# A change to a kernel

A Trainium2 kernel in raw Bass. Each change is traced through the code before it is run; then its result is given, and at the end why.

## The inputs

From the reference program:

~~~python
D_MODEL = 2048
BATCH = 1
SEQ = 256
DEPTH = 1
DEC_BATCH = 8
DEC_SEQ = 4
PAST_LEN = 2048
PAGE_SIZE = 128
MIX_A = D_MODEL // 2
MIX_B = D_MODEL - MIX_A
A_HEAD = 64
A_HEADS = MIX_A // A_HEAD
A_DECAY_RANK = 64
A_ICL_RANK = 64
A_GATE_RANK = 128
A_GN_EPS = A_HEAD * 1e-5
B_HEADS = 4
B_DV = MIX_B // B_HEADS
B_DQK = B_DV // 2
B_CONV = 4
B_CHUNK = 64
PEER_HEADS = 8
PEER_NKEYS = 128
PEER_NEXP = PEER_NKEYS * PEER_NKEYS
PEER_DKEY = 256
PEER_TOPK = 16
PEER_BLOCK = 128
NORM_EPS = 1e-6
A_SHIFT_COLS = 3 * MIX_A + A_DECAY_RANK + A_ICL_RANK + A_GATE_RANK
B_QK_COLS = 2 * B_HEADS * B_DQK
B_REST_COLS = 2 * MIX_B + 2 * B_HEADS
N_IN = A_SHIFT_COLS + B_QK_COLS + B_REST_COLS
A_SPLITS = (MIX_A, 2 * MIX_A, 3 * MIX_A, 3 * MIX_A + A_DECAY_RANK, 3 * MIX_A + A_DECAY_RANK + A_ICL_RANK)
B_SPLITS = (MIX_B, 2 * MIX_B, 2 * MIX_B + B_HEADS)
kernel_name = 'hybrid_rwkv7_mlstm_peer_step'
~~~

The reference program's inputs, by name, type and shape:

~~~text
x_prompt: float32 [1, 256, 2048]
x_sample: float32 [8, 4, 2048]
c_prompt: float32 [1, 2048]
c_sample: float32 [8, 2048]
state_rwkv_shift: float32 [1, 8, 3328]
state_rwkv_wkv: float32 [1, 8, 16, 64, 64]
state_mlstm_conv: float32 [1, 8, 3, 1024]
state_mlstm_C: float32 [1, 8, 4, 128, 256]
state_mlstm_n: float32 [1, 8, 4, 128]
state_mlstm_m: float32 [1, 8, 4]
w_ada: float32 [1, 2048, 12288]
b_ada: float32 [1, 12288]
norm_mix_g: float32 [1, 2048]
w_in: float32 [1, 2048, 6408]
a_mu: float32 [1, 3328]
a_w0: float32 [1, 1024]
a_w2: float32 [1, 64, 1024]
a_a0: float32 [1, 1024]
a_a2: float32 [1, 64, 1024]
a_g2: float32 [1, 128, 1024]
a_kk: float32 [1, 1024]
a_ka: float32 [1, 1024]
a_rk: float32 [1, 16, 64]
a_lnw: float32 [1, 1024]
a_lnb: float32 [1, 1024]
b_conv_w: float32 [1, 4, 1024]
b_conv_b: float32 [1, 1024]
b_ig_bias: float32 [1, 4]
b_fg_bias: float32 [1, 4]
b_norm_g: float32 [1, 1024]
w_out: float32 [1, 2048, 2048]
norm_ffn_g: float32 [1, 2048]
peer_wq: float32 [1, 2048, 2048]
peer_keys: float32 [1, 2, 8, 128, 128]
peer_u: float32 [1, 16384, 2048]
peer_v: float32 [1, 16384, 2048]
w_ada_final: float32 [2048, 4096]
b_ada_final: float32 [4096]
norm_final_g: float32 [2048]
~~~

## The kernel

This version passes the check below. Parts that the changes do not touch are left out, as marked.

~~~python
import math
from contextlib import ExitStack
import numpy as np
import concourse.bass as bass
from concourse import mybir
F32 = mybir.dt.float32
F32R = mybir.dt.float32r
U32 = mybir.dt.uint32
ALU = mybir.AluOpType
ACT = mybir.ActivationFunctionType
AX = mybir.AxisListType
P = 128
D = 2048
KT = D // P
TP, NB, TS = 256, 8, 4
SM = NB * TS
N = TP + SM
NS = NB + 1
# ... lines 19 to 49 left out
M_MODS = M_CST0 + CST0_N
# ... lines 51 to 62 left out
QUARTER = NK // 4
# ... lines 64 to 66 left out
M_ACTS = M_H2HI + KT * N
# ... lines 68 to 76 left out
M_TMP = M_HOT + 3 * HOT_TOKENS * 2 * NK
# ... lines 78 to 80 left out
def constants():
# ... lines 82 to 93 left out
    same = (s // TS == t // TS)[:SM, :SM]
# ... lines 95 to 104 left out
    same = s // TS == t // TS
# ... lines 106 to 108 left out
    put(c1, CST1, "seq", s // TS == np.arange(NB)[None, :])
    n = np.arange(N)
    starts = ((n >= TP) & ((n - TP) % TS == 0)) | (n == 0)
# ... lines 112 to 127 left out
    put(c1, CST1, "quad", (i % SM)[:, None] // TS == 4 * np.arange(2)[None, :] + (i // SM)[:, None])
    put(c1, CST1, "seqcol", np.broadcast_to(np.repeat(np.eye(NB), TS, axis=1), (P, NB, SM)))
# ... lines 130 to 133 left out
    def link(self, ins):
        self.n = self.n + 1
        ins.then_inc(self.sem, 1)
        self.eng.wait_ge(self.sem, self.n)
def build(nc, T):
    ctx = ExitStack()
    with ctx:
        kept = ctx.enter_context(nc.sbuf_tensor("kept", [P, M_BASE], F32))
        staged = ctx.enter_context(nc.sbuf_tensor("staged", [P, ARENA - M_BASE], F32))
        ps = [ctx.enter_context(nc.psum_tensor(f"bank{i}", [P, 512], F32)) for i in range(8)]
        sems = {}
        def S(name):
            if name not in sems:
                sems[name] = ctx.enter_context(nc.semaphore(name))
            return sems[name]
# ... lines 149 to 164 left out
        def over(v, axis, n):
            v = v.unsqueeze(axis)
            return v.broadcast_to([n if i == axis else d for i, d in enumerate(v.shape)])
        ident, ones, iota = cst0("ident"), cst0("ones"), cst0("iota")
        blk = cst1("blk")
        mods = words(M_MODS, 8, KT, NS)
        SH_A, SC_A, G_A, SH_C, SC_C, G_C, SH_F, SC_F = range(8)
# ... lines 172 to 315 left out
        xo = x1
        ysq = words(M_ACTS, KT, N)
        yn = words(M_ACTS + KT * N, KT, N)
        rms3 = words(M_ACTS + 2 * KT * N, 2, N)
        gain3 = words(M_ACTS + 2 * KT * N + 2 * N, KT, NS)
        xs3 = words(M_TMP, SM)
# ... lines 322 to 336 left out
        wg_at = za + MT * N
        wg_hi, wg_lo = parts("wg_hi", wg_at, KT, 36), parts("wg_lo", wg_at + KT * 36, KT, 36)
        y_hi, y_lo = parts("y_hi", m_yhi, KT, N), parts("y_lo", M_YMIX, KT, N)
        hi_out = [parts("hi_out0", m_hi_out, D), parts("hi_out1", m2, D)]
        assert m2 + D <= M_X1 and m_yhi + KT * N <= m2
        h2_hi, h2_lo = parts("h2_hi", M_H2HI, KT, N), parts("h2_lo", M_H2, KT, N)
        act_hi, act_lo = parts("act_hi", M_VACT, 2, 2, N), parts("act_lo", M_VACT + 4 * N, 2, 2, N)
        def samp(v):
            names = " ".join("xyz"[:len(v.shape) - 2])
            return v[..., TP:N].rearrange(f"p {names} (b t) -> p {names} b t", t=TS)
        ADA_TILES, Z_TILES = KT, 2 * AT - 2
        n_ada0 = 0
        n_z = n_ada0 + 2 * ADA_TILES
        n_ada1 = n_z + 50
        n_wo = n_ada1 + 4 * ADA_TILES
        n_q = n_wo + KT
        n_p = n_q + KT
        SEG = QUARTER
        segments = [("u", 0), ("u", 1), ("v", 0), ("u", 2), ("v", 1), ("u", 3), ("v", 2), ("v", 3)]
        n_end = n_p + len(segments) * SEG
        landed = [S(f"slot{i}_landed") for i in range(RING_SLOTS)]
        used = S("weights_used")
        def arrived(eng, n, i=0):
            eng.wait_ge(landed[n % RING_SLOTS], (i + (n // RING_SLOTS + 1)) * 16)
        def dense_index(n):
            return n - n_z if n < n_ada1 else n - n_wo + 50
        def acts_split_n(n):
            s = (n - n_p) // SEG
            return SEG * sum(what == "v" for what, _ in segments[:s]) + (n - n_p) % SEG
        def hi_slot(n):
            return hi_front[n % 2] if n < n_ada1 else hi_out[n % 2] if n < n_q else hi_peer[:, n % 2]
# ... lines 368 to 374 stand in the diff
        HI_ORDER = [0, 1, 2, 4] + [kt for b in range(3, KT - 3, 2) for kt in (b, b + 3)] + [13, 15]
        def xn_made(kt):
            return XN_ORDER.index(kt) + 1
        def h2_high(kt):
            at = HI_ORDER.index(kt)
            return HI_BASE["h2"] + at + 1 + (at >= 2)
        HEAD_ORDER = (0, 4, 1, 5, 2, 6, 3, 7)
        def head_bank(f):
            return 2 * (f // 4) + f % 2
        def head_rows(f, n=8):
            return slice(64 + 32 * (f // 4), 64 + 32 * (f // 4) + n)
        PART = [slice(64 * e, 64 * e + 64) for e in range(2)]
        QUAD = [slice(32 * e, 32 * e + 32) for e in range(4)]
        def x_sums(it, level, q):
            return 2 * LEVELS * it + 2 * level + q + 1
        def x_copies(it, level, q):
            return 2 * (LEVELS - 1) * it + 2 * (level - 1) + q + 1
        def t_sums(it, level, q, e):
            last = level == LEVELS - 1
            return (4 * (LEVELS - 2) + 2) * it + 4 * (level - 1) + (q if last else 2 * q + e) + 1
        def t_adds(it, level, q):
            return (4 * (LEVELS - 1) + 2) * it + 4 * level + 2 * q + 2
        T_ADDS = 4 * (LEVELS - 1) + 2
        GRAMS, MASKS, X_SUMS = 8 * PAIRS, LEVELS * PAIRS, 2 * LEVELS * PAIRS
        X_COPIES, T_SUMS = 2 * (LEVELS - 1) * PAIRS, (4 * (LEVELS - 2) + 2) * PAIRS
        ada_order = [SC_A, SH_A, G_A, SH_C, SC_C, G_C, SH_F, SC_F]
        def ada_tile(j, quarter):
            return (n_ada0 + j * KT if j < 2 else n_ada1 + (j - 4) * KT) + 4 * quarter
        def ada_bank(j, quarter):
            return ps[4 + quarter] if j < 2 else ps[6 + quarter % 2]
        def turn_bank(j):
# ... lines 406 to 415 left out
        def _(sp):
            def load(n, src, i=0, wait=True):
                if wait:
                    sp.wait_ge(used, i * RING_SLOTS + (n - RING_SLOTS + 1))
                sp.dma_start(ring[n % RING_SLOTS], src).then_inc(landed[n % RING_SLOTS], 16)
            def ada(j):
                part = ada_order[j]
                w, at = (T["w_ada"], part * D) if part < 6 else (T["w_adaf"], (part - 6) * D)
                for b in range(4):
                    for q in range(4):
                        n = ada_tile(j, b) + q
                        src = w[q * 512:(q + 1) * 512, at + b * 512:at + (b + 1) * 512]
                        if n >= RING_SLOTS:
                            sp.wait_ge(used, n - RING_SLOTS + 1)
                        sp.dma_start(ring[n % RING_SLOTS].rearrange("p (k c) -> p k c", k=4),
                                     src.rearrange("(k p) c -> p k c", p=P)).then_inc(landed[n % RING_SLOTS], 16)
            def tiles(n, src, count, at=0):
                with sp.Fori(0, count // RING_SLOTS) as i:
                    for j in range(RING_SLOTS):
                        load(n + j, src[bass.ds(i * RING_SLOTS + (at + j), 1)].rearrange("o p c -> (o p) c"), i)
            def load_gates(q, i, slot):
                sp.wait_ge(S("gates_applied"), i * 2 + (8 * (q - 1) + slot + 1))
                at = bass.ds(i * (2 * CHUNK * QUARTER) + slot * CHUNK * QUARTER, CHUNK * QUARTER)
                sp.dma_start(gates_in[slot], gates_dram[q - 1][:, at]).then_inc(S(f"gates_in{slot}"), 16)
# ... lines 440 to 442 left out
            def load_early(q, body, i=0):
                at = G_A * D + body * 512
                cols = slice(at, at + 512) if isinstance(i, int) else bass.ds(i * 512 + at, 512)
                if q >= 2 or body or not isinstance(i, int):
                    sp.wait_ge(S("early_used"), i * 4 + (4 * body + q - 1))
                sp.dma_start(early[q % 2].rearrange("p (k c) -> p k c", k=4),
# ... lines 449 to 466 left out
            with sp.Fori(0, 5) as i:
                load_body(4, AT + 4, 0, i=i)
            with sp.Fori(0, 2) as i:
# ... lines 470 to 473 left out
                load_z(48 + j, 24 + j)
            for j in range(2 + EARLY_PARTS, 8):
                ada(j)
            tiles(n_wo, T["w_out"], KT)
            tiles(n_q, T["w_q"], KT)
            v_dram = T["peer_v"].rearrange("(a b) d -> b a d", b=NK)
            for s, (what, q) in enumerate(segments):
                n0 = n_p + s * SEG
                if s == 3:
                    for slot in range(2):
                        sp.wait_ge(S(f"gates_stored{slot}"), 16 * (2 * GATE_BODIES + 1))
                if what == "u" and q < 2:
                    tiles(n0, T["peer_u"], SEG, q * QUARTER)
                elif what == "u":
                    with sp.Fori(0, SEG // 8) as i:
                        for j in range(8):
                            load(n0 + j, T["peer_u"][bass.ds(i * 8 + (q * QUARTER + j), 1)].rearrange("o p c -> (o p) c"),
                                 i * 2)
                            if j % 4 == 3:
                                load_gates(q - 1, i, j // 4)
                else:
                    for half in range(2):
                        with sp.Fori(0, SEG // 16) as i:
                            for j in range(8):
                                n = n0 + half * SEG // 2 + j
                                src = v_dram[bass.ds(i * 16 + (q * QUARTER + 2 * j), 2), :,
                                             half * D // 2:(half + 1) * D // 2]
                                sp.wait_ge(used, i * 8 + (n - RING_SLOTS + 1))
                                sp.dma_start(ring[n % RING_SLOTS].rearrange("p (b d) -> p b d", b=2),
                                             src.rearrange("b a d -> a b d")).then_inc(landed[n % RING_SLOTS], 16)
                                if s == 6 and j % 4 == 3:
# ... lines 505 to 512 stand in the diff
        def _(pool):
            for name, count in (("z_free", 2), ("zq_free", 2), ("zx_free", 2), ("out_free", 2), ("q_free", 2),
                                ("hot_done", 3), ("gelu_done", 4), ("gates_copied", 3), ("gates_stored0", 16),
                                ("gates_stored1", 16), ("g_mul", 3), ("x1_squared", 1), ("gates_applied", 2)):
                pool.sem_inc(S(name), count)
            def store_c(h):
                pool.wait_ge(S("upd_used"), (h + 1) * NS)
                pool.dma_start(T["c_s"][h], cring[:, h % 2]).then_inc(S(f"c_stored{h % 2}"), 16)
                pool.dma_start(T["c_p"][h], c_out[:, h % 2]).then_inc(S(f"cp_stored{h % 2}"), 16)
            def lo(n, i=0):
                for c in range(2):
                    cols = slice(c * D // 2, (c + 1) * D // 2)
                    pool.wait_ge(S("hi_ready"), i * 8 + (2 * dense_index(n) + c + 1))
                    pool.tensor_tensor(ring_lo[:, n % RING_SLOTS, cols], ring[n % RING_SLOTS][:, cols],
                                       hi_slot(n)[:, cols].bitcast(F32), ALU.subtract).then_inc(S("lo_ready"), 1)
            def lo_tiles(n, count):
                with pool.Fori(0, count // RING_SLOTS) as i:
                    for j in range(RING_SLOTS):
                        lo(n + j, i)
            lo_tiles(n_z, 48)
            for j in range(48, 50):
                lo(n_z + j)
            pool.wait_ge(used, n_z + 50)
            for h in range(BH):
                if h >= 2:
                    pool.wait_ge(S(f"c_stored{h % 2}"), 16)
                pool.dma_start(cring[:, h % 2], T["c0"][h]).then_inc(S(f"c_landed{h % 2}"), 16)
                if h >= 1:
                    store_c(h - 1)
                if h == 1:
                    pool.dma_start(T["m_all"], mo).then_inc(S("small_stored"), 16)
# ... lines 544 to 576 left out
            pool.wait_ge(S("rk_taken"), MT)
            pool.tensor_tensor(kf, kf, vf, ALU.mult).then_inc(S("bonus_ready"), 1)
            pool.wait_ge(S("tok_done"), GRAMS + 2)
            pool.tensor_tensor(vm, over(vtok_s2, 2, NB), over(over(cst1("seq"), 1, 4), 3, AHD), ALU.mult).then_inc(S("vm_ready"), 1)
            pool.wait_ge(S("state_step"), CH)
            pool.dma_start(T["wkv_p"], state).then_inc(S("wkv_stored"), 16)
            pool.wait_ge(S("wkv_new"), MT)
            pool.dma_start(T["wkv_s"], wkv_s).then_inc(S("wkv_stored"), 16)
            pool.wait_ge(S("wkv_stored"), 32)
            for j in range(2):
                lo(n_wo + j)
            pool.wait_ge(S("gated"), MT)
            pool.dma_start(x1, T["x"]).then_inc(S("reloaded"), 16)
            pool.dma_start(keys, T["keys"]).then_inc(S("reloaded"), 16)
            def pool_low(kt):
                pool.wait_ge(S("act_hi"), h2_high(kt))
                pool.tensor_tensor(h2_lo[:, kt, 0:TP], h2[:, kt, 0:TP], h2_hi[:, kt, 0:TP].bitcast(F32),
                                   ALU.subtract).then_inc(S("pool_split"), 1)
            for j in range(2, RING_SLOTS):
                lo(n_wo + j)
            lo_tiles(n_wo + RING_SLOTS, KT - RING_SLOTS)
            lo(n_q)
            for kt in H2_POOL:
                h2_kt = h2[:, kt, 0:TP]
                pool.wait_ge(S("xn_ready"), xn_made(kt))
                pool.tensor_scalar(h2_kt, h2_kt, mods[:, SH_C, kt, 0:1], None, ALU.add).then_inc(S("pool_shift"), 1)
                if kt > H2_POOL[0]:
                    pool_low(kt - 2)
            pool_low(H2_POOL[-1])
            for j in range(1, RING_SLOTS):
                lo(n_q + j)
# ... lines 608 to 613 stand in the diff
                                   ).then_inc(S("y_done_pool"), 1)
        @block.tensor
        def _(pe):
            def matmul(out, lhsT, rhs, start=True, stop=True):
                return pe.matmul(out, lhsT, rhs, start=start, stop=stop)
            def turn(out, in_):
                return pe.transpose(out, in_, ident[0:in_.shape[0], 0:in_.shape[0]])
            def norm_sum(sq, first, bank, parts, step=0):
                for kt in range(parts):
                    if kt == 0 or step:
                        pe.wait_ge(S("squares"), first + kt * step)
                    mm = matmul(ps[bank][:, 0:N], ones, sq[:, kt, :], kt == 0, kt == parts - 1)
                mm.then_inc(S("square_sum"), 1)
            def ada_turn(j):
                pe.wait_ge(S("ada_copied"), 4 * (j + 1))
                if j >= 2 + EARLY_PARTS:
                    pe.wait_ge(S("mods_raw"), parts_stored(j - 1))
                for b in range(4):
                    mm = matmul(turn_bank(j)[:, b * 4 * NS:(b + 1) * 4 * NS], adas[:, b * P:(b + 1) * P], cst1("fold"))
                mm.then_inc(S("ada_turned"), 1)
            def ada_step(j, quarter, q):
                nth = 4 * j + quarter
                if q == 0 and j:
                    pe.wait_ge(S("ada_copied"), nth - 3 if j == 1 else nth - 1)
                if q == 0 and j >= 2 + EARLY_PARTS and quarter == 1:
                    pe.wait_ge(S("mods_raw"), parts_stored(j - 1))
                out = ada_bank(j, quarter)
                n = ada_tile(j, quarter) + q
                arrived(pe, n)
                for i in range(4):
                    for g in range(4):
# ... lines 645 to 671 left out
            def dense(n, hi, lo, i, bank, split=None, middle=None):
                w_hi, w_lo = hi_slot(n), ring_lo[:, n % RING_SLOTS]
                rows = [*range(MT, KT), *range(MT)] if split == "y" else [*range(KT)]
                for kt in range(KT):
# ... lines 676 to 680 left out
                    if split == "h2":
                        if kt % 4 == 0:
                            pe.wait_ge(S("act_split"), SPLIT_BASE["h2"] + 1 + sum(t < kt + 4 for t in H2_DVE))
                            pe.wait_ge(S("pool_split"), sum(t < kt + 4 for t in H2_POOL))
# ... lines 685 to 1143 left out
            def u_segment(s, q):
                n0 = n_p + s * SEG
                def u_tile(i, j):
                    pe.wait_ge(S("gelu_done"), i * 4 + (q * SEG + j + 1))
# ... lines 1148 to 1150 left out
                if q == 1:
# ... lines 1152 to 1158 left out
                    with pe.Fori(0, GATE_BODIES) as i:
                        for j in range(4):
                            pe.wait_ge(S("gelu_done"), i * 4 + (q * SEG + 4 + j + 1))
# ... lines 1162 to 1165 left out
                else:
                    with pe.Fori(0, SEG // 4) as i:
# ... lines 1168 to 1177 left out
                for dt, e in turns:
                    if not both and (dt, e) == (0, 1):
                        pe.wait_ge(S("lo_ready"), i * 8 + (2 * dense_index(n) + 2))
                    if first and e == 0 and gelus and dt < 4:
                        pe.wait_ge(S("gelu_done"), gelus + dt + 1)
                    if first and e == 0 and taken is not None:
                        pe.wait_ge(S("out_taken"), taken + (dt + 1))
                    cols = slice((e * 8 + dt) * P, (e * 8 + dt + 1) * P)
                    for x, (w, a) in enumerate(((w_hi, act_hi), (w_hi, act_lo), (w_lo, act_hi))):
                        mm = matmul(ps[dt][:, 0:N], w[:, cols], a[:, slot, e, :], first and e == 0 and x == 0,
                                    last and e == 1 and x == 2)
                    if last and e == 1 and dt < 7:
                        mm.then_inc(S("v_sum"), 1)
                mm.then_inc(used, 1)
            def v_segment(s, q):
                n0 = n_p + s * SEG
                for half in range(2):
                    n = n0 + half * SEG // 2
                    before = 16 * q + 8 * half - 8
                    for j in range(4):
                        v_tile(n + j, 0, j == 0, False, before if before >= 0 else None,
                               min(q + 2, 4) * SEG if j == half == 0 and s < 7 else None)
                    with pe.Fori(1, 3) as i:
                        for j in range(4):
                            v_tile(n + j, i, False, False, None)
                    for j in range(4):
                        v_tile(n + j, 3, False, j == 3, None)
            for s, (what, q) in enumerate(segments):
                if what == "u":
                    u_segment(s, q)
                else:
# ... lines 1209 to 1215 stand in the diff
                mm = matmul(ps[0][:, 0:N], ones, ysq[:, kt, :], False, kt == KT - 1)
            mm.then_inc(S("square_sum"), 1)
        @block.scalar
        def _(act):
            chain = Chain(act, S("act_step"))
            eps = prm("eps", 0)
            def activate(out, in_, func, **kw):
                return act.activation(out, in_, func, **kw)
            def copy(out, in_):
                return act.activation(out, in_, ACT.Copy)
            def root(out, in_, scale, bias):
                return act.activation(out, in_, ACT.Sqrt, bias=bias, scale=scale)
            def norm_root(roots, c, bank):
                act.wait_ge(S("square_sum"), c)
                root(roots[:, 0, :], ps[bank][:, 0:N], 1.0 / D, eps).then_inc(S("norm_root"), 1)
            def ada_take(j, quarter):
                act.wait_ge(used, ada_tile(j, quarter) + 4)
                copy(adas[:, quarter * P:(quarter + 1) * P], ada_bank(j, quarter)[:, 0:P]).then_inc(S("ada_copied"), 1)
            def ada_store(j):
                act.wait_ge(S("ada_turned"), parts_turned(j))
                copy(mods[:, ada_order[j]].rearrange("p k s -> p (k s)"),
                     turn_bank(j)[:, 0:KT * NS]).then_inc(S("mods_raw"), 1)
            pending = [(j, q) for j in range(2 + EARLY_PARTS, 8) for q in range(4)]
            ada_steps = [0]
            def ada_more(count):
                assert ada_places[len(ada_steps) - 1] == count
                ada_steps.append(min(ada_steps[-1] + count, 96 - 16 * EARLY_PARTS))
                while 24 - 4 * EARLY_PARTS - len(pending) < ada_steps[-1] // 4:
                    j, q = pending.pop(0)
                    if q == 0 and j > 2 + EARLY_PARTS:
                        ada_store(j - 1)
                    ada_take(j, q)
            def early_take(i, first):
                act.wait_ge(S("early_used"), i * 4 + 4 * (first + 1))
                act.wait_ge(S("ada_turned"), i + (first + 5))
                copy(early_row, ps[6][:, 0:P]).then_inc(S("ada_copied"), 1)
            def hi(n, i=0):
# ... lines 1253 to 1255 left out
                for c in range(2):
                    cols = slice(c * D // 2, (c + 1) * D // 2)
                    copy(hi_slot(n)[:, cols], ring[n % RING_SLOTS][:, cols]).then_inc(S("hi_ready"), 1)
# ... lines 1259 to 1279 left out
            copy(wg_hi, aux("wg", KT, 36)).then_inc(S("act_hi"), 1)
            for b in range(4):
# ... lines 1282 to 1288 left out
                copy(mods[:, SH_A, kts].rearrange("p k s -> p (k s)"),
                     ps[3][:, b * 4 * NS:(b + 1) * 4 * NS]).then_inc(S("mods_raw"), 1)
                act.wait_ge(S("inputs_ready"), 1 + 2 * b + 1)
                for kt in range(4 * b, 4 * b + 4):
                    activate(h_hi[:, kt, 0:TP], hT[:, kt, 0:TP], ACT.Identity, bias=mods[:, SH_A, kt, 0:1]
                             ).then_inc(S("act_hi"), 1)
                act.wait_ge(S("inputs_ready"), 1 + 2 * b + 2)
                copy(h_hi[:, kts, TP:N], hT[:, kts, TP:N]).then_inc(S("act_hi"), 1)
# ... lines 1297 to 1300 left out
            with act.Fori(0, 2) as i:
                for j in range(4):
# ... lines 1303 to 1307 left out
                    copy(zq[:, j % 2, 3:TP + 3], ps[j % 2][:, 0:TP])
                    copy(zqs[:, j % 2, :, 3:7], ps[j % 2][:, TP:N].rearrange("p (b t) -> p b t", t=TS)).then_inc(S("z_free"), 1)
                    copy(zqs[:, j % 2, :, 0:3],
# ... lines 1311 to 1313 left out
            with act.Fori(0, 2) as i:
                for j in range(4):
# ... lines 1316 to 1319 left out
                    copy(bv[:, bass.ds(i * 4 + j, 1)].rearrange("p o n -> p (o n)"), ps[j % 2][:, 0:N]).then_inc(S("z_free"), 1)
# ... lines 1321 to 1337 left out
            def take_z(i, j, n):
# ... lines 1339 to 1342 left out
                copy(zx[:, j % 2, 1:TP + 1], ps[j % 2][:, 0:TP])
                copy(zxs[:, j % 2, :, 1:5], ps[j % 2][:, TP:N].rearrange("p (b t) -> p b t", t=TS)).then_inc(S("z_free"), 1)
                src = shift0[:, n] if isinstance(i, int) else shift0[:, bass.ds(i * 4 + n, 1)].rearrange("p o b -> p (o b)")
                copy(zxs[:, j % 2, :, 0], src).then_inc(S("zx_full"), 1)
# ... lines 1347 to 1352 left out
            copy(mods[:, G_A:G_A + 2].rearrange("p m k s -> p (m k s)"), ps[7][:, 0:2 * KT * NS]).then_inc(S("mods_raw"), 1)
# ... lines 1354 to 1358 left out
            for u in range(2 * BH):
                act.wait_ge(S("bc_ready"), u + 1)
                copy(bc[:, u // BH, u % BH, :], ps[2 + u % 6][:, 0:N]).then_inc(S("bc_done"), 1)
# ... lines 1362 to 1372 left out
            for h in range(BH):
                act.wait_ge(S("num_ready"), 3 * h + 1)
                copy(past, ps[0][:, 0:DV]).then_inc(S("head_taken"), 1)
# ... lines 1376 to 1407 left out
            for p in range(PAIRS):
                for u, dst in enumerate((vtok2, ktok2, G, AV)):
                    for half in range(2):
# ... lines 1411 to 1414 left out
                        copy(out, ps[4 + half][:, :].rearrange("p (h x) -> p h x", h=8)).then_inc(S("tok_done"), 1)
# ... lines 1416 to 1419 left out
                for half in range(2):
                    act.wait_ge(S("akv_ready"), 2 * p + half + 1)
                    copy(AV[:, 8 * half:8 * half + 8, 1], ps[4 + half][:, :].rearrange("p (h x) -> p h x", h=8)
# ... lines 1423 to 1425 left out
                for i in range(1, LEVELS):
                    for q in range(2):
                        act.wait_ge(S("x_sum"), x_sums(p, i, q))
                        copy(X[:, 8 * q:8 * q + 8].rearrange("p h t -> p (h t)"), ps[q][:, :]).then_inc(S("x_copied"), 1)
                    if p == 1 and i >= 2:
                        for e in range(2):
                            f = 2 * (i - 2) + e
                            act.wait_ge(S("rk_sum"), f + 1)
                            copy(k[:, f, :], ps[4 + e][:, 0:N]).then_inc(S("rk_taken"), 1)
                    ada_more(1)
                    ada_more(1)
                for g in range(2):
                    act.wait_ge(S("pu_ready"), 4 * p + g + 1)
                    copy(PU[:, 4 * g:4 * g + 4].rearrange("p h e x -> p (h e x)"), ps[g][:, :]).then_inc(S("pu_act"), 1)
# ... lines 1440 to 1442 left out
                for j in range(2):
# ... lines 1444 to 1448 left out
                    copy(ymix[:, 0:MT, (2 * p + j) * L:(2 * p + j + 1) * L],
# ... lines 1450 to 1453 left out
            copy(ktok_s2.rearrange("p h x -> p (h x)"), ps[1][:, 0:256]).then_inc(S("tok_done"), 1)
            act.wait_ge(S("x_sum"), X_SUMS + 2)
            copy(X_s.rearrange("p h t -> p (h t)"), ps[0][:, 0:4 * SM]).then_inc(S("x_copied"), 1)
            ada_more(3)
            act.wait_ge(S("w_sum"), 1)
            for hp in range(2):
                ins = copy(W_s[:, :, hp, :], ps[4 + hp][:, 0:P].rearrange("p (f i) -> p f i", f=2))
            ins.then_inc(S("w_copied"), 1)
            act.wait_ge(S("sa_sum"), 1)
            copy(SA_s.rearrange("p h i -> p (h i)"), ps[1][:, 0:256]).then_inc(S("sa_copied"), 1)
            act.wait_ge(S("yt_sum"), 1)
            for hp in range(2):
                ins = copy(Yt[:, :, hp, :], ps[2 + hp][:, 0:P].rearrange("p (f i) -> p f i", f=2))
# ... lines 1467 to 1469 left out
            for fi in range(2):
                ins = copy(ymix[:, fi:MT:2, TP:N], ps[2][:, fi * P:(fi + 1) * P].rearrange("p (g t) -> p g t", g=4))
# ... lines 1472 to 1474 left out
            copy(y_hi[:, MT:KT], ymix[:, MT:KT]).then_inc(S("act_hi"), 1)
# ... lines 1476 to 1485 left out
            for i, f in enumerate(HEAD_ORDER):
                act.wait_ge(S("gated"), i + 1)
                copy(y_hi[:, f], ymix[:, f]).then_inc(S("act_hi"), 1)
# ... lines 1489 to 1501 left out
            for at, kt in enumerate(HI_ORDER):
                if at == 2:
                    act.wait_ge(S("inputs_ready"), 12)
                    copy(h2_hi[:, :, TP:N], h2[:, :, TP:N]).then_inc(S("act_hi"), 1)
                if kt in H2_POOL:
                    act.wait_ge(S("pool_shift"), H2_POOL.index(kt) + 1)
                    copy(h2_hi[:, kt, 0:TP], h2[:, kt, 0:TP]).then_inc(S("act_hi"), 1)
                else:
                    act.wait_ge(S("xn_ready"), xn_made(kt))
                    activate(h2_hi[:, kt, 0:TP], h2[:, kt, 0:TP], ACT.Identity, bias=mods[:, SH_C, kt, 0:1]
                             ).then_inc(S("act_hi"), 1)
            with act.Fori(0, KT // 4) as i:
                for j in range(4):
                    act.wait_ge(used, i * 4 + (n_q + j + 1))
                    hi(n_q + j + 2, i)
                    copy(qT[:, bass.ds(i * 4 + j, 1)].rearrange("p o n -> p (o n)"), ps[j % 2][:, 0:N]).then_inc(S("q_free"), 1)
            for b in range(3):
                w = P if b < 2 else SM
                act.wait_ge(S("scores"), b + 1)
                for q in range(4):
                    ins = copy(sc[0:w, b, 4 * q:4 * q + 4].rearrange("p g k -> p (g k)"), ps[4 * (b % 2) + q][0:w, :])
                ins.then_inc(S("score_copied"), 1)
            for s, (what, q) in enumerate(segments):
                n0 = n_p + s * SEG
                def tile(i, j, ahead=True):
                    act.wait_ge(used, i * 4 + (n0 + j + 1))
                    if ahead:
                        hi(n0 + j + 2, i)
                    if what == "u":
                        activate(acts[q % 2][:, bass.ds(i * 4 + j, 1), :].rearrange("p o n -> p (o n)"), ps[j % 4][:, 0:N],
                                 ACT.Gelu).then_inc(S("gelu_done"), 1)
                def y_square(kt):
                    act.wait_ge(S("out_taken"), 48 + kt + 1)
                    activate(ysq[:, kt, :], xo[:, kt, :], ACT.Square).then_inc(S("squares"), 1)
                def take_gates(i, j):
                    act.wait_ge(S(f"gates_stored{j % 2}"), i * 32 + 16 * (j // 2 + 1))
                    for e in range(3):
                        act.wait_ge(S("g_mul"), i * 12 + (3 * j + e + 4))
                        copy(stage[j % 2][:, :, e * HOT_TOKENS:(e + 1) * HOT_TOKENS, :],
                             ps[4 + e][:, 0:HOT_TOKENS * NK].rearrange("p (t q k) -> p q t k", q=4, k=QUARTER)[:, 1:4]
                             ).then_inc(S("gates_copied"), 1)
                    act.wait_ge(S("gates_copied"), i * 12 + (3 * j + 6))
                    width = GATE_TOKENS * QUARTER
                    at = bass.ds(i * (4 * width) + j * width, width)
                    act.dma_start(gates_dram[:, :, at].rearrange("q p c -> p q c"),
                                  stage[j % 2].rearrange("p q t k -> p q (t k)")).then_inc(S(f"gates_stored{j % 2}"), 16)
                if s == 1:
                    for j in range(4):
                        tile(0, j)
                    with act.Fori(0, GATE_BODIES) as i:
                        for j in range(4):
                            tile(i, 4 + j)
                            take_gates(i, j)
                    for j in range(4):
                        tile(1 + GATE_BODIES, j)
                elif s == 0:
                    with act.Fori(0, SEG // 4 - 1) as i:
                        for j in range(4):
                            tile(i, j)
                    act.wait_ge(S("exp_arg"), 3)
                    activate(best, best, ACT.Exp).then_inc(S("exp_done"), 1)
                    for j in range(4):
                        tile(SEG // 4 - 1, j)
                elif s == 7:
                    with act.Fori(0, 4) as i:
                        for j in range(4):
                            tile(i, j)
                    for j in range(4):
                        tile(4, j)
                        for kt in (2 * j, 2 * j + 1):
                            y_square(kt)
# ... lines 1573 to 1580 stand in the diff
                            tile(i, j)
            root(words(M_TMP, 1), eps, 1.0 / D, eps)
# ... lines 1583 to 1589 stand in the diff
        @block.vector
        def _(dve):
            chain = Chain(dve, S("dve_step"))
            link = chain.link
            tt = dve.tensor_tensor
            stt = dve.scalar_tensor_tensor
            def ts(out, in_, s1, s2, op0, op1=None):
                if op1 is None:
                    return dve.tensor_scalar(out, in_, s1, None, op0)
                return dve.tensor_scalar(out, in_, s1, s2, op0, op1)
            def add_bias(first, count):
                m = mods[:, first:first + count].rearrange("p m k s -> p (m k) s")
                link(tt(m, m, over(prm("bada", first * KT, count * KT), 2, NS), ALU.add))
            dve.wait_ge(S("cond_sig"), 1)
            link(dve.memset(silc, 0.0))
            tt(silc[:, :, 0:NS], craw, csig, ALU.mult).then_inc(S("inputs_ready"), 1)
            dve.wait_ge(S("norm_root"), 1)
            link(dve.reciprocal(rms[:, 1, :], rms[:, 0, :]))
            dve.wait_ge(S("act_hi"), 1)
            tt(wg_lo, aux("wg", KT, 36), wg_hi.bitcast(F32), ALU.subtract).then_inc(S("act_split"), 1)
            dve.wait_ge(S("mods_raw"), 1)
            add_bias(SC_A, 1)
            link(stt(out=gain, in0=mods[:, SC_A], scalar=1.0, in1=over(prm("gmix"), 2, NS), op0=ALU.add, op1=ALU.mult))
            for kt in range(KT):
                stt(out=hT[:, kt, 0:TP], in0=xT[:, kt, 0:TP], scalar=gain[:, kt, 0:1], in1=rms[:, 1, 0:TP],
                    op0=ALU.mult, op1=ALU.mult)
            hs = samp(hT)
            link(tt(hT[:, :, TP:N], xT[:, :, TP:N], over(rms[:, 1, TP:N], 1, KT), ALU.mult))
            link(tt(hs, hs, over(gain[:, :, 1:], 3, TS), ALU.mult))
            for b in range(4):
                kts = slice(4 * b, 4 * b + 4)
                m = mods[:, SH_A, kts]
# ... lines 1622 to 1624 left out
                tt(hs[:, kts], hs[:, kts], over(mods[:, SH_A, kts, 1:], 3, TS), ALU.add).then_inc(S("inputs_ready"), 1)
                for kt in range(4 * b, 4 * b + 4):
                    dve.wait_ge(S("act_hi"), HI_BASE["h"] + 5 * b + kt % 4 + 1)
                    stt(out=h_lo[:, kt, 0:TP], in0=hT[:, kt, 0:TP], scalar=mods[:, SH_A, kt, 0:1],
# ... lines 1629 to 1636 left out
            for is_k in range(2):
                scale = 1.0 if is_k == 0 else DQK ** -0.5
                for j in range(4):
# ... lines 1640 to 1654 left out
                    c4 = [conv[:, e, TP + 3:TP + 3 + 56].rearrange("p (b t) -> p b t", t=7)[:, :, 0:TS] for e in range(2)]
                    stt(out=qk[:, n, TP:N].rearrange("p (b t) -> p b t", t=TS), in0=c4[0], scalar=scale, in1=c4[1],
# ... lines 1657 to 1667 left out
            link(tt(row["g2"][:, TP:N:TS], row["g"][:, TP:N:TS], aux("m0", rows=BH), ALU.max))
# ... lines 1669 to 1671 left out
            tt(samp(row["ws"]), samp(row["g"]), over(row["mx"][:, TP + 3:N:TS], 2, TS), ALU.subtract)
            link(tt(row["wi"][:, 0:SM].rearrange("p (b t) -> p b t", t=TS), over(aux("m0", rows=BH), 2, TS),
                    samp(row["mx"]), ALU.subtract))
            dve.tensor_copy(mo, row["m"][:, TP - 1:N:TS]).then_inc(S("exp_arg"), 1)
            zxs = zx[:, :, TP + 1:ZXW].rearrange("p s (b t) -> p s b t", t=5)
            zds = zd[:, 0, TP:ZXW - 1].rearrange("p (b t) -> p b t", t=5)
            def shift_z(i, j, n, dst, at):
# ... lines 1679 to 1687 left out
                stt(out=out[:, TP:N].rearrange("p (b t) -> p b t", t=TS), in0=zds[:, :, 1:5], scalar=mu,
# ... lines 1689 to 1727 left out
            def past_queries(h):
                link(tt(qw[:, 0, :], qk[:, h, TP:N], wib[:, h, :], ALU.mult))
                tt(qw[:, 1, :].rearrange("p (b t) -> p b t", t=TS), qw[:, 0, :].rearrange("p (b t) -> p b t", t=TS),
                   over(n0[:, h, :], 2, TS), ALU.mult)
# ... lines 1732 to 1747 left out
            for h in range(BH):
# ... lines 1749 to 1753 left out
                link(dve.reciprocal(rec[:, 0, :], rec[:, 0, :]))
# ... lines 1755 to 1762 left out
                for u in range(NB):
                    dve.wait_ge(S("upd_ready"), h * NS + u + 1)
                    c_u = cring[:, h % 2, u, :]
                    stt(out=c_u, in0=c_u, scalar=wib[:, h, u * TS + 3:u * TS + 4], in1=ps[4 + u % 4][:, 0:DV], op0=ALU.mult,
                        op1=ALU.add).then_inc(S("upd_used"), 1)
                link(tt(n_out[:, h, 1:NS], n0[:, h, :], wib[:, h, TS - 1:SM:TS], ALU.mult))
# ... lines 1769 to 1776 left out
                link(dve.reciprocal(rec[:, 1, :], rec[:, 1, :]))
# ... lines 1778 to 1797 left out
            dve.reciprocal(headed, headed).then_inc(S("head_inverse"), 1)
            centre, end = lg[:, :, L // 2 - 1:TP:L], lg[:, :, L - 1:TP:L]
            dve.tensor_copy(cen[:, 0], centre)
            dve.tensor_copy(cen_s, lg[:, :, TP + TS - 1:N:TS])
# ... lines 1802 to 1918 left out
            dve.reciprocal(headed, headed).then_inc(S("head_inverse"), 1)
# ... lines 1920 to 1933 left out
            def gated_add(src, dst, gate, gate_s):
                own = src[:, TP:N].rearrange("p (b t) -> p b t", t=TS)
                link(tt(own, own, over(gate_s, 2, TS), ALU.mult))
# ... lines 1937 to 1944 left out
            link(stt(out=gain2, in0=mods[:, SC_C], scalar=1.0, in1=over(prm("gffn"), 2, NS), op0=ALU.add, op1=ALU.mult))
            base = chain.n
            with dve.Fori(0, KT // 4) as i:
                chain.n = i * 4 + base
                for j in range(4):
# ... lines 1950 to 1956 left out
                    ga = at(mods[:, G_A])
# ... lines 1958 to 1960 left out
            h2s = samp(h2)
            link(tt(h2s, samp(x1), over(gain2[:, :, 1:], 3, TS), ALU.mult))
            dve.wait_ge(S("norm_root"), 2)
            link(dve.reciprocal(ps[3][:, 0:N], rms2[:, 0, :]))
            def h2_low(kt):
                dve.wait_ge(S("act_hi"), h2_high(kt))
                stt(out=h2_lo[:, kt, 0:TP], in0=h2[:, kt, 0:TP], scalar=mods[:, SH_C, kt, 0:1],
# ... lines 1968 to 1972 left out
            for at, kt in enumerate(XN_ORDER):
                h2_row(kt)
                if at == 1:
                    link(tt(h2[:, :, TP:N], h2[:, :, TP:N], over(ps[3][:, TP:N], 1, KT), ALU.mult))
                    tt(h2s, h2s, over(mods[:, SH_C, :, 1:], 3, TS), ALU.add).then_inc(S("inputs_ready"), 1)
# ... lines 1978 to 2028 left out
            for b in range(3):
                R = slice(0, P if b < 2 else SM)
                link(dve.tensor_reduce(psum8[R, b, 0], best[R, b], AX.X, ALU.add))
                link(dve.reciprocal(psum8[R, b, 1], psum8[R, b, 0]))
# ... lines 2033 to 2059 left out
                    for e in range(3):
                        hot_rows(i, j + 1, e)
            def apply_gates(q, i, slot):
                dve.wait_ge(S(f"gates_in{slot}"), i * 16 + 16 * (4 * (q - 1) + 1))
                a = acts[q % 2][:, :, bass.ds(i * (2 * CHUNK) + slot * CHUNK, CHUNK)]
                tt(a, a, gates_in[slot].rearrange("p (t k) -> p k t", k=QUARTER), ALU.mult).then_inc(S("gates_applied"), 1)
            def split_acts(n, q, at, i=0):
                dve.wait_ge(used, i * 4 + (n - 1))
                a = acts[q % 2][:, bass.ds(i * 8 + at, 2), :]
                dve.tensor_copy(act_hi[:, n % 2], a).then_inc(S("acts_hi"), 1)
                dve.wait_ge(S("acts_hi"), i * 4 + (acts_split_n(n) + 1))
                tt(act_lo[:, n % 2], a, act_hi[:, n % 2].bitcast(F32), ALU.subtract).then_inc(S("acts_split"), 1)
            def v_acts(s, q):
                n0 = n_p + s * SEG
                if s != 7:
                    split_acts(n0, q, 0)
                for half in range(2):
                    n1 = n0 + half * SEG // 2
                    if s == 6:
                        for j in range(1, 16):
                            split_acts(n1 + j, q, 2 * j)
                            if half == 0 and j == 1:
                                dve.wait_ge(S("gelu_done"), 4 * SEG + 4)
                            if j % 4 == 3:
                                apply_gates(3, 2 * half + j // 8, j // 4 % 2)
                    elif s == 7 and half == 1:
                        for j in range(1, 16):
                            split_acts(n1 + j, q, 2 * j)
                            if j == 9:
                                dve.wait_ge(S("squares"), 1 + KT + 8)
                            if j >= 9:
# ... lines 2091 to 2097 stand in the diff
                                split_acts(n1 + j, q, 2 * j, i)
                        for j in range(13, 16):
                            split_acts(n1 + j, q, 2 * j)
                    if half == 0:
                        split_acts(n1 + SEG // 2, q, 0)
                    elif s == 6:
                        dve.wait_ge(S("gates_applied"), 8 * 3 + 2)
                        split_acts(n0 + SEG, 3, 0)
                    for dt in range(8):
                        k_ = 16 * q + 8 * half + dt
                        if k_:
                            dve.wait_ge(S("out_taken"), k_)
                        if dt < 7:
                            dve.wait_ge(S("v_sum"), 7 * (2 * q + half) + dt + 1)
                        else:
                            dve.wait_ge(used, n1 + SEG // 2)
                        m = half * 8 + dt
                        gated_add(ps[dt], xo[:, m, :], mods[:, G_C, m, 0:1], mods[:, G_C, m, 1:NS]
                                  ).then_inc(S("out_taken"), 1)
            for s, (what, q) in enumerate(segments):
                if s == 1:
                    link(dve.tensor_copy(ps[7][:, 0:NK], iota))
                    for e in range(3):
                        hot_rows(0, 0, e)
                    dve.wait_ge(S("gelu_done"), SEG + 4)
                    with dve.Fori(0, GATE_BODIES - 1) as i:
                        for j in range(4):
                            make_hots(i, j)
                    for j in range(4):
                        make_hots(GATE_BODIES - 1, j, j == 3)
                    dve.wait_ge(S("g_mul"), 12 * GATE_BODIES + 3)
                    for slot in range(2):
                        dve.wait_ge(S(f"gates_stored{slot}"), 16 * (2 * GATE_BODIES + 1))
                elif what == "u" and q:
                    dve.wait_ge(S("gelu_done"), q * SEG + 4)
                    with dve.Fori(0, 4) as i:
                        for slot in range(2):
                            apply_gates(q - 1, i, slot)
                elif what == "v":
                    if q:
                        dve.wait_ge(S("gates_applied"), 8 * q + 2)
# ... lines 2139 to 2153 stand in the diff
}
def tiled(w):
    c = w.shape[1] // P
    return np.ascontiguousarray(w.reshape(KT, P, c, P).transpose(2, 1, 0, 3)).reshape(c, P, D)
def by_tile(a, n=P):
    a = a.reshape(-1, a.shape[-1] // n, n)
    return a.transpose(2, 1, 0)
def kernel(x_prompt, x_sample, c_prompt, c_sample, state_rwkv_shift, state_rwkv_wkv, state_mlstm_conv,
           state_mlstm_C, state_mlstm_n, state_mlstm_m, w_ada, b_ada, norm_mix_g, w_in, a_mu, a_w0, a_w2,
           a_a0, a_a2, a_g2, a_kk, a_ka, a_rk, a_lnw, a_lnb, b_conv_w, b_conv_b, b_ig_bias, b_fg_bias,
           b_norm_g, w_out, norm_ffn_g, peer_wq, peer_keys, peer_u, peer_v, w_ada_final, b_ada_final,
           norm_final_g):
    import concourse.bacc as bacc
    from concourse.bass_utils import run_bass_kernel_spmd
    f = np.float32
    A = lambda a: np.asarray(a)
    c0, c1 = constants()
    prm = np.zeros((P, PRM_N), f)
    def vec(name, a):
        at, n = PRM[name]
        prm[:, at:at + n] = A(a).reshape(n, P).T
    for name, a in (("mu", a_mu), ("w0", a_w0), ("a0", a_a0), ("kk", a_kk), ("ka", a_ka), ("rk", a_rk), ("lnw", a_lnw),
                    ("lnb", a_lnb), ("convw", b_conv_w), ("convb", b_conv_b), ("bnorm", b_norm_g),
                    ("gmix", norm_mix_g), ("gffn", norm_ffn_g), ("gfin", norm_final_g)):
        vec(name, a)
    vec("bada", np.concatenate([A(b_ada)[0], A(b_ada_final)]))
    at = PRM["gatebias"][0]
    prm[0:BH, at] = A(b_ig_bias)[0]
    prm[32:32 + BH, at] = A(b_fg_bias)[0]
    prm[:, PRM["eps"][0]] = 1e-6
    prm[:, PRM["gneps"][0]] = AHD * 1e-5
# ... lines 2185 to 2225 left out
    out = (y[:TP].reshape(1, TP, D), y[TP:].reshape(NB, TS, D),
# ... lines 2227 to 2230 left out
~~~

## The check

Each version is built for the chip and then run in the instruction-level simulator with its race detector on. The run must end, and the outputs must be finite and agree with the reference within bounds. A version can fail by a data race, a semaphore race, a deadlock, NaN or inf, wrong values, a read of memory that it has not written, or a refusal by the build. The simulator fills memory that was never written with NaN and refuses most reads of bytes that still belong to an earlier tile.

## Change 1, to the kernel above

~~~diff
--- before.py
+++ after.py
@@ -368,7 +368,8 @@
         SPLITS = {"h": (4, 5), "y": (8, 1)}
         HI_BASE = {"h": 1, "y": 21, "h2": 30}
         SPLIT_BASE = {"h": 1, "y": 21, "h2": 30}
-        YN_POOL = [kt for kt in range(KT) if kt % 2 == 1]
+        YN_POOL = [3, 6, 9, 12, 14]
+        YN_ACT = [kt for kt in range(KT) if kt not in YN_POOL]
         H2_POOL = list(range(3, KT, 2))
         H2_DVE = [kt for kt in range(KT) if kt not in H2_POOL]
         XN_ORDER = [0, 1, 3, 2] + [kt for b in range(5, KT, 2) for kt in (b, b - 1)]
@@ -505,8 +506,8 @@
                                     load_gates(3, half * 2 + i, j // 4)
             sp.wait_ge(S("y_done"), 1)
             for b in range(4):
-                sp.wait_ge(S("y_done_act"), 2 * b + 2)
-                sp.wait_ge(S("y_done_pool"), 2 * b + 2)
+                sp.wait_ge(S("y_done_act"), sum(kt < 4 * b + 4 for kt in YN_ACT))
+                sp.wait_ge(S("y_done_pool"), sum(kt < 4 * b + 4 for kt in YN_POOL))
                 sp.dma_start(T["y"][:, 4 * b:4 * b + 4], yn[:, 4 * b:4 * b + 4]).then_inc(S("y_stored"), 16)
             sp.wait_ge(S("y_stored"), 64)
         @block.gpsimd
@@ -608,6 +609,10 @@
             lo_tiles(n_q + RING_SLOTS, n_end - n_q - RING_SLOTS)
             for slot in range(2):
                 pool.wait_ge(S(f"c_stored{slot}"), 32)
+            pool.wait_ge(S("final_step"), 4)
+            pool.tensor_tensor(yn[:, :, TP:N], yn[:, :, TP:N], over(xs3, 1, KT), ALU.mult).then_inc(S("final_step"), 1)
+            pool.wait_ge(S("final_step"), 5)
+            pool.tensor_tensor(samp(yn), samp(yn), over(mods[:, SH_F, :, 1:], 3, TS), ALU.add).then_inc(S("y_done"), 1)
             for kt in YN_POOL:
                 pool.wait_ge(S("xn_ready"), KT + kt + 1)
                 pool.tensor_scalar(yn[:, kt, 0:TP], yn[:, kt, 0:TP], mods[:, SH_F, kt, 0:1], None, ALU.add
@@ -1209,7 +1214,7 @@
                     pe.wait_ge(S("gates_copied"), 12 * GATE_BODIES + 3)
                     v_segment(s, q)
             pe.wait_ge(S("out_taken"), 57)
-            pe.wait_ge(S("y_half_sum"), 1)
+            pe.wait_ge(S("final_step"), 1)
             matmul(ps[0][:, 0:N], ones, ysq[:, 0, :], True, False)
             for kt in range(8, KT):
                 pe.wait_ge(S("squares"), 1 + KT + kt + 1)
@@ -1573,8 +1578,8 @@
                     with act.Fori(0, 2) as i:
                         for j in range(4):
                             tile(i, 20 + j)
-                    for j in range(4):
-                        tile(SEG // 4 - 1, j, j < 2)
+                    for j in range(2):
+                        tile(SEG // 4 - 1, j)
                 else:
                     with act.Fori(0, SEG // 4) as i:
                         for j in range(4):
@@ -1583,7 +1588,7 @@
             for kt in range(8, KT):
                 y_square(kt)
             norm_root(rms3, 3, 0)
-            for kt in range(0, KT, 2):
+            for kt in YN_ACT:
                 act.wait_ge(S("xn_ready"), KT + kt + 1)
                 activate(yn[:, kt, 0:TP], yn[:, kt, 0:TP], ACT.Identity, bias=mods[:, SH_F, kt, 0:1]
                          ).then_inc(S("y_done_act"), 1)
@@ -2091,7 +2096,7 @@
                                 link(tt(ysq[:, 0], ysq[:, 0], ysq[:, j - 8], ALU.add))
                         link(stt(out=gain3, in0=mods[:, SC_F], scalar=1.0, in1=over(prm("gfin"), 2, NS), op0=ALU.add,
                                  op1=ALU.mult))
-                        dve.sem_inc(S("y_half_sum"), 1)
+                        dve.sem_inc(S("final_step"), 1)
                     else:
                         with dve.Fori(0, 3) as i:
                             for j in range(1, 5):
@@ -2139,15 +2144,14 @@
                     v_acts(s, q)
             dve.wait_ge(S("out_taken"), 64)
             yns = samp(yn)
-            link(tt(yns, samp(xo), over(gain3[:, :, 1:], 3, TS), ALU.mult))
+            tt(yns, samp(xo), over(gain3[:, :, 1:], 3, TS), ALU.mult).then_inc(S("final_step"), 1)
             dve.wait_ge(S("norm_root"), 3)
-            link(dve.reciprocal(ps[3][:, 0:N], rms3[:, 0, :]))
+            dve.reciprocal(ps[3][:, 0:N], rms3[:, 0, :]).then_inc(S("final_step"), 1)
+            dve.wait_ge(S("final_step"), 3)
+            dve.tensor_copy(xs3, ps[3][:, TP:N]).then_inc(S("final_step"), 1)
             for kt in range(KT):
                 stt(out=yn[:, kt, 0:TP], in0=xo[:, kt, 0:TP], scalar=gain3[:, kt, 0:1], in1=ps[3][:, 0:TP],
                     op0=ALU.mult, op1=ALU.mult).then_inc(S("xn_ready"), 1)
-                if kt == 3:
-                    link(tt(yn[:, :, TP:N], yn[:, :, TP:N], over(ps[3][:, TP:N], 1, KT), ALU.mult))
-                    tt(yns, yns, over(mods[:, SH_F, :, 1:], 3, TS), ALU.add).then_inc(S("y_done"), 1)
 OUTS = {
     "y": (P, KT, N), "shift_all": (P, AT, NS), "wkv_p": (P, MT, AHD), "wkv_s": (P, MT, NB, AHD),
     "conv_all": (P, MT, NS, 3), "c_p": (BH, P, DV), "c_s": (BH, P, NB, DV), "n_all": (P, BH, NS), "m_all": (BH, NS),
~~~

### Trace

1. The hunks, in order.
 - Lists: `YN_POOL` becomes [3, 6, 9, 12, 14]; `YN_ACT` is the other eleven.
 - SP: the thresholds on `y_done_act` and `y_done_pool` before four stores of `yn`.
 - Pool: two new `tensor_tensor` on the sample columns of `yn`, reading `xs3` and `mods`; `final_step` waits 4 and 5; `y_done` moves here.
 - PE: waits `final_step` 1 in place of `y_half_sum` 1.
 - ACT: the last two `tile` calls of segment 7 go; the final loop walks `YN_ACT`.
 - DVE: `sem_inc` on `final_step`; the tail writes `yn` sample columns, `ps[3]` and `xs3`, incrementing `final_step` three times; the sample work at `kt == 3` goes.

2. Partition of the rows. `YN_ACT` = 0, 1, 2, 4, 5, 7, 8, 10, 11, 13, 15, which is 11 rows; with 5 Pool rows that makes 16, none twice. For the SP thresholds, b=0 gives ACT 3 (0,1,2) and Pool 1 (3). b=1 gives 6 and 2. b=2 gives 9 (through 11) and 3. b=3 gives 11 and 5. Each engine goes upward and increments once per row, so each threshold names exactly the rows below 4b+4. Every wait is reachable.

3. `xn_ready` in the tail. DVE writes `yn[:, kt, 0:TP]` in order kt = 0..15, one increment each, on top of the KT from the h2 phase. ACT waits `KT + kt + 1`: 17 for row 0, 24 for row 7, 32 for row 15. Pool waits 20 for row 3 and 31 for row 14. Each count includes the row read, and no row is rewritten by DVE later.

4. Values of `final_step`. The printed `pool.sem_inc` preload list does not contain the name, so it starts at 0. DVE adds 1 after the linked `gain3`; the sample `tt` brings 2, the reciprocal 3, the `tensor_copy` 4. Pool waits 4, adds the fifth, and waits 5. Can a different increment meet a wait? The first four come from one engine in program order, and the `sem_inc` comes before the `tt` is dispatched. Pool's own increment cannot arrive before 4. DVE's wait at 3 therefore needs its own first three, Pool's 4 needs all of DVE's, and Pool's 5 needs all five. Every one is determined.

5. PE at `final_step` 1. The guard covers the read of `ysq[:, 0, :]`, which DVE folds with `link(tt(ysq[:, 0], ...))`. The Trainium skill warns that a sequencer-only increment is no completion signal. Here `link` waits on the engine-attached count before the `sem_inc` executes, for the folds and for `gain3`, so the fold has landed at 1. A later value of 2 or more also implies it. PE's next rows wait `squares` separately.

6. DVE read-after-write. The sample `tt` reads `xo` after `out_taken` 64 and `gain3` after its link. The Trainium skill states that a same-engine read of fresh data needs a semaphore. The reciprocal writes `ps[3]`; `dve.wait_ge(S("final_step"), 3)` stands before both the `tensor_copy` and the sixteen `stt`, replacing the lost link. The copy's output `xs3` is not read by DVE. Dropping two links leaves `dve_step` at smaller values, and no printed `link` follows.

7. Bank `ps[3]`. The last PE use of bank 3 is the v sum, taken by `gated_add` before `out_taken` 64. PE afterwards writes only `ps[0]`, and ACT reads `ps[0]` for the root. DVE alone touches bank 3 here, so no bank conflict arises.

8. Pool operands. `over(xs3, 1, KT)` is [128, 16, 32], as is `yn[:, :, TP:N]`. The second instruction has `samp(yn)` [128, 16, 8, 4] and `over(mods[:, SH_F, :, 1:], 3, TS)` of the same shape. The earlier Pool `vm` multiply already has three free dims with broadcasts. All operands are float32 in SBUF; Pool cannot reach PSUM, and the copy into `xs3` is what makes it unnecessary. The first product is written in place on identical elements.

9. Pool ordering. Pool's read of the `yn` sample columns needs DVE's second increment, and that of `xs3` the fourth; both lie under the wait at 4. The second Pool op reads the first's output under the wait at 5. `mods[:, SH_F]` was biased by DVE earlier in its queue, on lines left out, and the existing Pool `tensor_scalar` reads that part too. Meanwhile DVE writes columns 0:TP only, disjoint from TP:N. `y_done` fires on the second op, and SP waits it before any store.

10. Is there a cycle? DVE's tail waits `out_taken`, `norm_root` 3 and its own count. `norm_root` needs `square_sum` from PE, which needs `final_step` 1 and `squares`; none of them waits on Pool's final work. Pool first finishes `lo_tiles` and the `c_stored` waits, which come before this phase. The chain ends.

11. The removed ACT tiles. In segment 7, `tile(7, 2, False)` and `tile(7, 3, False)` did no `hi` and no activation; they only waited `used` at n0+31 and n0+32. The remaining j = 0, 1 still produce `hi` of n0+30 and n0+31, the last two. Which accesses lost a guard? `y_square(8)` waits `out_taken` 57, which DVE gives after `v_sum`; `y_square(15)` waits 64, which follows `used` at the segment end. The `rms3` write follows `square_sum` 3, hence everything PE read.

12. The dummy `root(words(M_TMP, 1), ...)` has no wait of its own and now may run while PE works on the last two tiles. Does it touch bytes PE reads, such as `act_hi`, `hi_peer` or `ring_lo`? `M_TMP` begins after the three hot buffers, whose use belongs to segment 1; the rest of the layout and those bases are left out. No printed line shows an overlap, so this stays open and is not a finding.

13. `xs3` against the dummy. ACT's dummy writes word 0 of `M_TMP`, and DVE writes words 0..31. The dummy comes before `norm_root(rms3, 3, 0)` in ACT's strict FIFO, and DVE waits `norm_root` 3 before the reciprocal and thus the copy. The copy overwrites the dummy's word; Pool then sees four-byte values from DVE only.

14. Values. Old: sample = (x·gain)·(1/rms) + shift. New: the same three operations in the same order, with the reciprocal moved through an exact float32 copy. Prompt rows keep `stt` followed by a shift on one of two engines.

15. Weighing. No fault was established. The riskiest new access is Pool's read of `xs3` and of the `yn` sample columns, closed by `pool.wait_ge(S("final_step"), 4)`. The remaining risk is the earlier dummy write at `M_TMP` under a layout partly left out. The forecast is that the version passes.

Verdict before the run: it passes the check (chance of passing: 85 in 100).

### Result

The version passed the check. It also gave the right result on a Trainium2 chip.

## Why change 1 passed

A near version failed with a data race:

~~~text
PsumBankConflict: PSUM bank conflict (core 0): Activation READ(bank3) and the earlier DVE READ(bank3) both use PSUM bank 3, partitions 0-31, and nothing orders them: the earlier instruction is DVE instruction #1998 and engine Activation is only synchronized with DVE instructions through #1986.
[cut]
~~~

From that version to this one:

~~~diff
--- before.py
+++ after.py
@@ -1589,6 +1589,4 @@
                 y_square(kt)
             norm_root(rms3, 3, 0)
-            act.wait_ge(S("final_step"), 3)
-            copy(xs3, ps[3][:, TP:N]).then_inc(S("final_step"), 1)
             for kt in YN_ACT:
                 act.wait_ge(S("xn_ready"), KT + kt + 1)
@@ -2151,4 +2149,5 @@
             dve.reciprocal(ps[3][:, 0:N], rms3[:, 0, :]).then_inc(S("final_step"), 1)
             dve.wait_ge(S("final_step"), 3)
+            dve.tensor_copy(xs3, ps[3][:, TP:N]).then_inc(S("final_step"), 1)
             for kt in range(KT):
                 stt(out=yn[:, kt, 0:TP], in0=xo[:, kt, 0:TP], scalar=gain3[:, kt, 0:1], in1=ps[3][:, 0:TP],
~~~

The place that could most easily break is bank 3 in the tail. DVE's sixteen `stt` calls read `ps[3][:, 0:TP]`, and Pool, which cannot reach PSUM, needs `ps[3][:, TP:N]` copied into `xs3`. The line that keeps this right is `dve.tensor_copy(xs3, ps[3][:, TP:N])`, on DVE's own queue: only one engine reads the bank.

The near version did the copy on ACT behind `act.wait_ge(S("final_step"), 3)`. That wait orders ACT after the reciprocal but not against the `stt` reads that follow it. The message names "Activation READ(bank3)" and "DVE READ(bank3)", with DVE #1998 against synchronization through #1986. The ACT read is likely the `copy`, and #1998 likely one of the `stt` calls, since the message prints no source lines.

The rule is in the message and in the Trainium skill's PSUM page: two different engines on one bank and quadrant collide, reads against reads included, even at disjoint columns. Pool's use of the result is ordered by `pool.wait_ge(S("final_step"), 4)`, and its second operation by the wait at 5. DVE's read after its own reciprocal is held by `dve.wait_ge(S("final_step"), 3)`.

The trace in hindsight. The forecast was right. Step 7 decided it: "DVE alone touches bank 3 here, so no bank conflict arises", the point where the near version failed. Step 15 nevertheless ranked the read of `xs3` as riskiest.

Step 6 is false in "Dropping two links": the tail loses three, around the sample multiply, the reciprocal and the multiply at `kt == 3`. Step 9 is loose in "reads that part too": both read `mods[:, SH_F]`, but the existing `tensor_scalar` reads only column `0:1` of it and the new operation reads `1:`.

Step 9 on the bias and step 12 on `M_TMP` rested on left-out lines. The pass settles both for the simulator; the chip run gave the right result as well.

To carry over. When a value in PSUM is handed to another engine through a copy, check which engine makes the copy and whether any other engine reads the same bank at that time, since reads against reads collide even at disjoint columns.
